# A change to a kernel

A Trainium2 kernel in Tile for eight cores. Each change is traced through the code before it is run; then its result is given, and at the end why.

## The inputs

From the reference program:

~~~python
D_MODEL = 1024
BATCH = 1
SEQ = 128
DEPTH = 1
DEC_BATCH = 1
DEC_SEQ = 512
PAST_LEN = 128
GRID_W = 64
EPS = 1e-6
POOL_WIDTH = 256
POOL_GROUPS = 4
POOL_WINDOWS = (2, 4, 8, 16)
HYENA_WIDTH = 256
HYENA_BANDS = 16
HYENA_EMB = 1 + 2 * HYENA_BANDS
HYENA_FFN = 64
SCONV_WIDTH = 256
NA_HEADS = 8
NA_HEAD_DIM = 64
NA_WIDTH = NA_HEADS * NA_HEAD_DIM
NA_ROWS = 8
NA_COLS = 16
QBLK_COLS = 16
KBLK_COLS = 32
CTX_QBLK = 128
N_BRANCH = 4
IN_WIDTH = POOL_WIDTH + 3 * HYENA_WIDTH + 3 * SCONV_WIDTH + 3 * NA_WIDTH
MOE_GROUPS = 4
MOE_EXPERTS_PER_GROUP = 8
MOE_TOP_K = 2
MOE_D_FF = 256
kernel_name = 'hybrid_dit_step'
~~~

The reference program's inputs, by name, type and shape, before any split over the cores:

~~~text
x_prompt: bfloat16 [1, 128, 1024]
x_sample: bfloat16 [1, 512, 1024]
cache_k: bfloat16 [1, 1, 128, 8, 64]
cache_v: bfloat16 [1, 1, 128, 8, 64]
c: bfloat16 [1, 1024]
c_ctx: bfloat16 [1024]
w_ada: bfloat16 [1, 1024, 6144]
b_ada: bfloat16 [1, 6144]
norm_mix: bfloat16 [1, 1024]
w_in: bfloat16 [1, 1024, 3328]
w_gate: bfloat16 [1, 1024, 4096]
b_gate: bfloat16 [1, 4096]
pool_w: bfloat16 [1, 4, 64, 64]
pool_scale: bfloat16 [1, 256]
hyena_conv: bfloat16 [1, 3, 768]
hyena_f1: bfloat16 [1, 33, 64]
hyena_fb1: bfloat16 [1, 64]
hyena_f2: bfloat16 [1, 64, 64]
hyena_fb2: bfloat16 [1, 64]
hyena_f3: bfloat16 [1, 64, 256]
hyena_freq: bfloat16 [1, 64]
hyena_decay: bfloat16 [1, 256]
hyena_bias: bfloat16 [1, 256]
sconv_w: bfloat16 [1, 3, 256]
na_rpb: bfloat16 [1, 8, 15, 31]
w_br_a: bfloat16 [1, 256, 1024]
w_br_b: bfloat16 [1, 256, 1024]
w_br_c: bfloat16 [1, 256, 1024]
w_br_d: bfloat16 [1, 512, 1024]
w_out: bfloat16 [1, 1024, 1024]
norm_ffn: bfloat16 [1, 1024]
w_route_group: bfloat16 [1, 1024, 4]
b_route_group: bfloat16 [1, 4]
w_route_exp: bfloat16 [1, 4, 1024, 8]
b_route_exp: bfloat16 [1, 4, 8]
w_e_gate: bfloat16 [1, 4, 8, 1024, 256]
w_e_up: bfloat16 [1, 4, 8, 1024, 256]
w_e_down: bfloat16 [1, 4, 8, 256, 1024]
norm_final: bfloat16 [1024]
~~~

## The kernel

This version passes the check below. Parts that the changes do not touch are left out, as marked.

~~~python
import numpy as np
import ml_dtypes
from concourse import mybir, bass
from concourse.libnrt import PhysicalAddress, get_dma_mask_from_physical, logical_to_physical_core_id
BF = mybir.dt.bfloat16
F32 = mybir.dt.float32
I32 = mybir.dt.int32
AF = mybir.ActivationFunctionType
ALU = mybir.AluOpType
AX = mybir.AxisListType
ALLC = ("core_a", "core_b", "hbm")
GRP = [list(range(8))]
EPS = 1e-6
NTOK = 640
SHIFTS = (0, -8, -8, -16)
def input_shard_spec():
    return {
        "cache_k": (None, None, None, ALLC, None),
        "cache_v": (None, None, None, ALLC, None),
        "na_rpb": (None, ALLC, None, None),
        "pool_w": (None, ("core_a", "core_b"), None, "hbm"),
        "pool_scale": (None, ALLC),
        "hyena_f3": (None, None, ALLC),
        "hyena_decay": (None, ALLC),
        "hyena_bias": (None, ALLC),
        "sconv_w": (None, None, ALLC),
        "w_br_a": (None, None, ALLC),
        "w_br_b": (None, None, ALLC),
        "w_br_c": (None, None, ALLC),
        "w_br_d": (None, None, ALLC),
        "w_e_gate": (None, ("core_a", "core_b"), "hbm", None, None),
        "w_e_up": (None, ("core_a", "core_b"), "hbm", None, None),
        "w_e_down": (None, ("core_a", "core_b"), "hbm", None, None),
    }
def _bf(a):
    return np.ascontiguousarray(a).astype(ml_dtypes.bfloat16)
def _dft(L):
    n = 3 * L // 2
    half = n // 2
    k = np.arange(half) + 0.5
    t = np.arange(L)
    ang = 2 * np.pi * np.outer(t, k) / n
    fwd = np.concatenate([np.cos(ang), np.sin(ang)], axis=1)
    ang2 = 2 * np.pi * np.outer(k, t + L // 2) / n
    inv = np.concatenate([np.cos(ang2), np.sin(ang2)], axis=0) * (2.0 / n)
    return fwd, inv
def _ztab(L):
    t = np.arange(L, dtype=np.float64)
    w = (2.0 * np.pi / L) * t
    bands = np.linspace(1e-4, 15, 16)
    return np.concatenate([(t / (L - 1))[:, None], np.cos(w[:, None] * bands), -np.sin(w[:, None] * bands)], axis=-1)
def _consts():
    c = {}
    ident = np.eye(128)
    tri = np.zeros((128, 80))
    for p in range(80):
        tri[:p, p] = 1.0
    ones = np.ones((128, 128))
    iota = np.tile(np.arange(128)[None, :], (128, 1))
    fold = np.zeros((128, 144))
    fold[np.arange(128), 64 + np.arange(128) % 16] = 1.0
    c["misc"] = _bf(np.concatenate([ident, tri, ones, iota, fold], axis=1))
    fs, gs = _dft(512)
    fp, gpp = _dft(128)
    c["fs"] = _bf(fs.reshape(4, 128, 768).transpose(1, 0, 2).reshape(128, -1))
    c["gs"] = _bf(gs.reshape(6, 128, 512).transpose(1, 0, 2).reshape(128, -1))
    gpt = np.zeros((128, 2, 128))
    gpt[:96] = gpp.reshape(2, 96, 128).transpose(1, 0, 2)
    c["fgp"] = _bf(np.concatenate([fp, gpt.reshape(128, 256)], axis=1))
    c["zt"] = np.ascontiguousarray(np.concatenate([_ztab(128), _ztab(512)], axis=0).T).astype(np.float32)
    dist = np.zeros((128, 5))
    dist[:, 0] = -np.abs(np.arange(128) - 64) / 64.0
    for j in range(4):
        dist[:, 1 + j] = -np.abs(np.arange(128) + 128 * j - 256) / 256.0
    f32c = np.zeros((128, 8))
    f32c[:, 0:5] = dist
    f32c[:, 5] = 640 + np.arange(128)
    f32c[:, 6] = -0.5
    f32c[:, 7] = -640 - np.arange(128)
    c["f32c"] = f32c.astype(np.float32)
    mask = np.zeros((16, 8, 4, 8, 32), np.float32)
    for n in range(4):
        kcs = 16 * n + SHIFTS[n]
        for i in range(16):
            qc = 16 * n + i
            ws = min(max(qc - 8, 0), 48)
            for j in range(32):
                kc = kcs + j
                if not (ws <= kc < ws + 16):
                    mask[i, :, n, :, j] = -1e30
    c["mask"] = _bf(mask.reshape(128, 1024))
    pa = np.zeros((4, 128, 11, 128))
    for g, win in enumerate((2, 4, 8, 16)):
        def amat(L):
            t = np.arange(L)
            lo = np.clip(t - win // 2, 0, L)
            hi = np.clip(t - win // 2 + win, 0, L)
            a = np.zeros((L, L))
            for x in range(L):
                a[lo[x]:hi[x], x] = 1.0 / (hi[x] - lo[x])
                a[x, x] -= 1.0
            return a
        pa[g, :, 0] = amat(128)
        a = amat(512)
        b = 1
        for j in range(4):
            for k in (j - 1, j, j + 1):
                if 0 <= k < 4:
                    pa[g, :, b] = a[k * 128:(k + 1) * 128, j * 128:(j + 1) * 128]
                    b += 1
    c["pool"] = _bf(pa.reshape(4, 128, 11 * 128))
    vals = np.zeros((80, 8, 4, 5))
    for r in range(8):
        vals[:, r, :, 0] = 80 * r
    vals[:, :, :, 1] = np.arange(80)[:, None, None]
    vals[:, :, :, 4] = 1.0
    c["vals"] = _bf(vals.reshape(80, 160))
    return c
def kernel(tc, ins, outs):
    nc = tc.nc
    sp, ac, gp, ve, pe = nc.sync, nc.scalar, nc.gpsimd, nc.vector, nc.tensor
    C = {k: nc.inline_tensor(v, name="cst_" + k).ap() for k, v in _consts().items()}
    def I(name):
        a = ins[name]
        return a.ap() if hasattr(a, "ap") and callable(a.ap) else a[:]
    pid = nc.sync.partition_id()
    with tc.sbuf_pool(name="sb", bufs=1) as sb, tc.sbuf_pool(name="wk", bufs=2) as wk, \
            tc.psum_pool(name="psa", bufs=4) as psa, tc.psum_pool(name="pst", bufs=2) as pst, \
            tc.psum_pool(name="pss", bufs=2) as pss:
        _body(tc, nc, ins, outs, C, pid, sb, wk, psa, pst, pss)
def _chip_plan(node):
    phys = [logical_to_physical_core_id(k, node) for k in range(128)]
    out = {}
    for k, ph in enumerate(phys):
        first = k - k % 8
        root = phys[first]
        masks = [get_dma_mask_from_physical(p, root) for p in phys[first + 1:first + 8]]
        mask = get_dma_mask_from_physical(ph, root) if k % 8 else 0
        out[ph] = (k % 8, root, mask, sum(m.bit_count() for m in masks))
    return out
def _body(tc, nc, ins, outs, C, pid, sb, wk, psa, pst, pss):
    sp, ac, gp, ve, pe = nc.sync, nc.scalar, nc.gpsimd, nc.vector, nc.tensor
    ds = bass.ds
    TAGS = {"wo": "b1", "yx": "b1", "yfa": "b1", "junk2": "b12", "xg2": "b11", "xn2": "b7", "xgt2": "b12", "xgt3": "b13", "xt": "b2", "wgu2": "b2", "hT": "b3", "sel": "b3", "x2": "b11", "wcat": "b16", "wed2": "b16", "x1": "hn0", "kva": "zt", "wad2": "b4", "adb": "b4",
            "ht0": "ht", "ht1": "ht", "hct": "ht", "hr0": "hr", "hr1": "hr", "zt1": "hr", "yt": "hn0", "fs": "b5", "yda": "b5", "weu3": "b5",
            "gs": "b6", "wed3": "b6", "wgt": "b7", "weg3": "b7", "mask": "b8", "h2": "b8", "dhi": "b9", "zrow": "b9",
            "wad1": "b10", "G2": "b10", "y3a": "b11", "prod": "b12", "yf": "b12", "gt": "b13", "mo": "b13",
            "s3": "b14", "nlb": "b9", "hn0": "hn0", "poolc": "b15"}
    def T(shape, dt, name):
        return sb.tile(shape, dt, name=name, tag=TAGS.get(name, name))
    def W(shape, dt, tag, bufs=None):
        return wk.tile(shape, dt, name=tag, tag=tag) if bufs is None else wk.tile(shape, dt, name=tag, tag=tag, bufs=bufs)
    def PA():
        return psa.tile([128, 512], F32, name="pa", tag="pa")
    def PT():
        return pst.tile([128, 1024], BF, name="pt", tag="pt")
    def PS():
        return pss.tile([128, 512], F32, name="psm", tag="psm")
    def act(out, in_, func, **kw):
        return ac.activation(out, in_, func, **kw)
    gate_i = [0]
    def after(ap):
        g = nc.dram_tensor(f"gate{gate_i[0]}", [1, 1], ap.dtype)
        gate_i[0] += 1
        sp.dma_start(out=g.ap(), in_=ap)
    crow = T([26, 128], BF, "crow")
    frow = T([3, 64], BF, "frow")
    misc = T([128, 608], BF, "misc")
    ident = misc[:, 0:128]
    tri = misc[0:80, 128:208]
    ones = misc[:, 208:336]
    iota = misc[:, 336:464]
    fold = misc[:, 464:608]
    wad1 = T([128, 8, 256], BF, "wad1")
    wada = ins["w_ada"][0].rearrange("(k p) e -> p k e", p=128)
    xt = T([128, 5, 1024], BF, "xt")
    xs = ins["x_sample"][0].rearrange("(r c) d -> c r d", c=64)
    f32c = T([128, 8], F32, "f32c")
    win = ins["w_in"][0].rearrange("(k p) e -> p k e", p=128)
    wcat = T([128, 8, 448], BF, "wcat")
    w0, w1, w2, w3 = wcat[:, :, 0:128], wcat[:, :, 128:256], wcat[:, :, 256:352], wcat[:, :, 352:448]
    grp = pid // 2
    prow = T([16, 128], BF, "prow")
    zt = T([33, 640], F32, "zt")
    hf1 = T([33, 64], BF, "hf1")
    hf2 = T([64, 64], BF, "hf2")
    hf3 = T([64, 32], BF, "hf3")
    dec = T([128, 32], BF, "dec")
    wad2 = T([128, 8, 512], BF, "wad2")
    bad2 = T([8, 128], BF, "bad2")
    identf = T([128, 128], F32, "identf")
    rpad = T([16, 64], BF, "rpad")
    rpd = nc.dram_tensor("rpd", [18, 64], BF)
    bias = T([128, 4, 256], BF, "bias")
    mask = T([128, 4, 256], BF, "mask")
    rpe = nc.dram_tensor("rpe", [3, 16, 15, 32], BF)
    ckd = T([128, 128], BF, "ckd")
    cv = T([128, 64], BF, "cv")
    fs = T([128, 4, 768], BF, "fs")
    fgp = T([128, 448], BF, "fgp")
    poolc = T([128, 11, 128], BF, "poolc")
    poolw = T([128, 32], BF, "poolw")
    wgt = T([128, 8, 4, 128], BF, "wgt")
    wgs = ins["w_gate"][0].rearrange("(k p) (b c) -> p k b c", p=128, b=4)
    gs = T([128, 6, 512], BF, "gs")
    hp = T([96, 644], BF, "hp")
    zc = T([32, 644], BF, "zc")
    def bcast(out_ap, in_ap, **kw):
        with tc.collective(replica_groups=GRP, shared_outs=[out_ap], sems=1) as cc:
            (r,) = cc.sems
            inc = cc.remote_dma_broadcast_einops(out_ap, in_ap, remote_sem=r, **kw)
            cc.wait_inc(r, inc, acquire=[out_ap])
    def warm(n):
        pw = PA()
        for i in range(n):
            pe.matmul(pw[:], lhsT=ident, rhs=xt[:, 1, 0:512], start=True, stop=True)
    E = mybir.EngineType
    man = tc.manual_schedule(engines={E.SP, E.PE, E.Activation, E.DVE, E.Pool})
    man.__enter__()
    ve.memset(prow[:], 0.0)
    ac.dma_start(out=crow[0:8, :], in_=ins["c"][0].rearrange("(k p) -> k p", p=128))
    ac.dma_start(out=crow[8:16, :], in_=ins["c_ctx"].ap().rearrange("(k p) -> k p", p=128))
    ac.dma_start(out=crow[18:26, :], in_=ins["norm_mix"][0].rearrange("(k p) -> k p", p=128))
    gp.memset(rpad[:], 0.0)
    gp.dma_start(out=rpad[0:15, 16:47], in_=ins["na_rpb"][0, 0])
    gp.dma_start(out=frow[0:1, :], in_=ins["hyena_freq"].ap())
    gp.dma_start(out=frow[1:2, :], in_=ins["hyena_fb1"].ap())
    gp.dma_start(out=frow[2:3, :], in_=ins["hyena_fb2"].ap())
    gp.dma_start(out=hf1[:], in_=ins["hyena_f1"][0])
    gp.dma_start(out=f32c[:], in_=C["f32c"])
    gp.dma_start(out=rpd[1:17, :], in_=rpad[:])
    gp.dma_start(out=hf2[:], in_=ins["hyena_f2"][0])
    gp.dma_start(out=hf3[:], in_=ins["hyena_f3"][0])
    gp.dma_start(out=dec[:], in_=ins["hyena_decay"][0].partition_broadcast(128))
    sp.dma_start(out=misc[:], in_=C["misc"])
    for j in range(4):
        sp.dma_start(out=xt[:, 1 + j, :], in_=xs[16 * j:16 * j + 16])
    sp.dma_start(out=xt[:, 0, :], in_=ins["x_prompt"][0])
    sp.dma_start(out=crow[16:18, :], in_=ins["b_ada"][0][ds(pid * 256, 256)].rearrange("(j p) -> j p", p=128))
    sp.dma_start(out=wad1[:], in_=wada[:, :, ds(pid * 256, 256)])
    sp.dma_start(out=zt[:], in_=C["zt"])
    sp.dma_start(out=w0[:, :, 0:64], in_=win[:, :, ds(pid * 64 + 1792, 64)])
    sp.dma_start(out=w0[:, :, 64:128], in_=win[:, :, ds(pid * 64 + 2304, 64)])
    MAGIC = 12582912.0
    sil = T([16, 128], BF, "sil")
    act(sil[:], crow[0:16, :], AF.Silu)
    ss = T([128, 6], F32, "ss")
    ve.memset(ss[:, 5:6], 0.0)
    junk = T([128, 1024], BF, "junk")
    junk2 = T([128, 1024], BF, "junk2")
    for j in (1, 3, 0):
        act(junk[:], xt[:, j, :], AF.Square, accum_out=ss[:, j:j + 1])
    pt = PT()
    pe.transpose(pt[:, 0:16], sil[:], ident[0:16, 0:16])
    pe.transpose(pt[:, 16:42], crow[:], ident[0:26, 0:26])
    scT = T([128, 16], BF, "scT")
    prA = T([128, 16], F32, "prA")
    ve.scalar_tensor_tensor(out=junk2[:], in0=xt[:, 2, :], scalar=1.0, in1=xt[:, 2, :], op0=ALU.mult, op1=ALU.mult, accum_out=ss[:, 2:3])
    ve.tensor_copy(out=scT[:], in_=pt[:, 0:16])
    ve.tensor_copy(out=prA[:, 0:10], in_=pt[:, 32:42])
    scv = scT[:].rearrange("p (m k) -> p k m", m=2)
    ve.scalar_tensor_tensor(out=junk2[:], in0=xt[:, 4, :], scalar=1.0, in1=xt[:, 4, :], op0=ALU.mult, op1=ALU.mult, accum_out=ss[:, 4:5])
    pt = PT()
    pe.transpose(pt[0:64, 0:3], frow[:], ident[0:3, 0:3])
    msx = T([128, 5], F32, "msx")
    ve.tensor_scalar(out=msx[:], in0=ss[:, 0:5], scalar1=1.0 / 1024, scalar2=EPS, op0=ALU.mult, op1=ALU.add)
    rstd = T([128, 5], F32, "rstd")
    gp.tensor_tensor(out=rstd[:], in0=msx[:], in1=f32c[:, 6:7].to_broadcast([128, 5]), op=ALU.pow)
    prF = T([64, 3], F32, "prF")
    ve.tensor_copy(out=prF[:], in_=pt[0:64, 0:3])
    hf1f = T([33, 64], F32, "hf1f")
    ve.tensor_copy(out=hf1f[:], in_=hf1[:])
    hf2f = T([64, 64], F32, "hf2f")
    ve.tensor_copy(out=hf2f[:], in_=hf2[:])
    fsc = T([64, 1], F32, "fsc")
    ve.tensor_scalar(out=fsc[:], in0=prF[:, 0:1], scalar1=1.0 / (2 * np.pi), scalar2=None, op0=ALU.mult)
    fbs = T([64, 2], F32, "fbs")
    ve.tensor_mul(out=fbs[:], in0=prF[:, 1:3], in1=fsc[:].to_broadcast([64, 2]))
    dhi = T([128, 5, 128], BF, "dhi")
    dlo = T([128, 5, 128], BF, "dlo")
    def diag(t, j, r):
        ve.tensor_scalar(out=t[:, j, :], in0=ident, scalar1=r[:, j:j + 1], scalar2=None, op0=ALU.mult)
# ... lines 283 to 285 left out
    ve.tensor_copy(out=rhi[:], in_=rstd[:])
    ve.tensor_sub(out=rlo[:], in0=rstd[:], in1=rhi[:])
# ... lines 288 to 293 left out
    for j in range(2):
        ve.tensor_scalar(out=adm[:, j, :], in0=pa[:, 2 * j:2 * j + 2], scalar1=prA[:, j:j + 1], scalar2=None, op0=ALU.add)
    for j in (1, 2, 3, 4, 0):
        if j != 1:
# ... lines 298 to 303 left out
    ve.scalar_tensor_tensor(out=geff[:], in0=adv[:, 8:16, :], scalar=1.0,
                            in1=prA[:, 2:10].unsqueeze(2).to_broadcast([128, 8, 2]), op0=ALU.add, op1=ALU.mult)
    def filt_mm(w, h):
        pS = PA()
        pP = PS()
        pe.matmul(pS[0:64, :], lhsT=w[:], rhs=h[:, 128:640], start=True, stop=True)
        pe.matmul(pP[0:64, 0:128], lhsT=w[:], rhs=h[:, 0:128], start=True, stop=True)
        return pS, pP
# ... lines 312 to 361 left out
    sp.dma_start(out=xo[16:80, :], in_=ins["x_sample"][0][ds(pid * 64, 64)])
    gp.tensor_scalar(out=rr[:], in0=tt[:], scalar1=MAGIC, scalar2=MAGIC, op0=ALU.add, op1=ALU.subtract)
    gp.tensor_sub(out=tt[:], in0=tt[:], in1=rr[:])
    gp.memset(hp[:], 0.0)
    gp.memset(zc[:], 0.0)
    hT = T([128, 8, 640], BF, "hT")
    for k in range(8):
# ... lines 369 to 373 left out
        if k % 2 == 0:
            ve.tensor_scalar(out=hT[:, k, 128:640], in0=pa[:], scalar1=geff[:, k, 0:1], scalar2=adv[:, k, 0:1], op0=ALU.mult, op1=ALU.add)
        else:
            act(hT[:, k, 128:640], pa[:], AF.Identity, scale=geff[:, k, 0:1], bias=adv[:, k, 0:1])
    act(hn0[:], tt[:], AF.Sin, scale=6.2831852)
    for kk in range(2):
# ... lines 380 to 385 left out
        for k4 in range(4):
            k = kk * 4 + k4
            if kk == 0:
                ve.tensor_scalar(out=hT[:, k, 0:128], in0=pa[:, k4 * 128:(k4 + 1) * 128], scalar1=geff[:, k, 1:2], scalar2=adv[:, k, 1:2], op0=ALU.mult, op1=ALU.add)
            else:
                act(hT[:, k, 0:128], pa[:, k4 * 128:(k4 + 1) * 128], AF.Identity, scale=geff[:, k, 1:2], bias=adv[:, k, 1:2])
    edec = T([128, 5, 32], F32, "edec")
    zrow = T([128, 1024], BF, "zrow")
    yD = nc.dram_tensor("yD", [768, 1024], BF)
# ... lines 395 to 428 left out
    def proj(wt, m, part="SP", bufs=None):
        pS, pP = bufs or (PA(), PS())
        for k in range(8 if "S" in part else 0):
            pe.matmul(pS[0:m, :], lhsT=wt[:, k, 0:m], rhs=hT[:, k, 128:640], start=(k == 0), stop=(k == 7))
        for k in range(8 if "P" in part else 0):
            pe.matmul(pP[0:m, 0:128], lhsT=wt[:, k, 0:m], rhs=hT[:, k, 0:128], start=(k == 0), stop=(k == 7))
        return pS, pP
    q2 = T([128, 640], BF, "q2")
    k2 = T([128, 640], BF, "k2")
    def qk_out(sl, p):
        ve.tensor_scalar(out=q2[0:64, sl], in0=p[0:64], scalar1=0.125, scalar2=None, op0=ALU.mult)
        ve.scalar_tensor_tensor(out=q2[64:128, sl], in0=p[0:64], scalar=0.125, in1=q2[0:64, sl], op0=ALU.mult, op1=ALU.subtract)
        act(k2[64:128, sl], p[64:128], AF.Copy)
        act(k2[0:64, sl], p[64:128], AF.Copy)
    pS, pP = proj(w0, 128, "S")
    qk_out(slice(128, 640), pS[:, :])
    pS2, pP2 = filt_mm(hf2f, hn0)
    tt2 = T([64, 640], F32, "ht1")
# ... lines 447 to 450 left out
    proj(w0, 128, "P", (pS, pP))
    qk_out(slice(0, 128), pP[:, 0:128])
    ve.tensor_scalar(out=rr2[:], in0=tt2[:], scalar1=MAGIC, scalar2=MAGIC, op0=ALU.add, op1=ALU.subtract)
    ve.tensor_sub(out=tt2[:], in0=tt2[:], in1=rr2[:])
    act(hn1[:], tt2[:], AF.Sin, scale=6.2831852)
# ... lines 456 to 459 left out
    ve.tensor_copy(out=vp[:, 0:128], in_=pP[:, 0:128])
# ... lines 461 to 466 left out
    ve.tensor_copy(out=ck2[:], in_=pt[:, 0:128])
    ve.tensor_copy(out=prT[:], in_=pt[:, 128:144])
# ... lines 469 to 473 left out
    def S(n):
# ... lines 475 to 485 left out
        ve.tensor_reduce(out=nmx[:], in_=pa[:, 0:w], axis=AX.X, op=ALU.max, negate=True)
        P = W([128, 384], BF, "P", bufs=3)
# ... lines 488 to 490 left out
    def SM(n):
        w, P, sm = st[n]
        rc = W([128, 1], F32, "rc", bufs=5)
        ve.reciprocal(out=rc[:], in_=sm[:])
        ve.tensor_scalar(out=P[:, 0:w], in0=P[:, 0:w], scalar1=rc[:], scalar2=None, op0=ALU.mult)
    def TR(n):
        w, P, sm = st[n]
        ptt = PT()
        for c in range(w // 128):
            pe.transpose(ptt[:, c * 128:(c + 1) * 128], P[:, c * 128:(c + 1) * 128], ident)
        PTt = W([128, 384], BF, "PTt", bufs=3)
        act(PTt[:, 0:w], ptt[:, 0:w], AF.Copy)
        st[n] = PTt
    def PV(n):
        PTt = st[n]
        po = PS()
        if n < 0:
            pe.matmul(po[0:64, 0:128], lhsT=Vt[:, 8, :], rhs=PTt[:, 0:128], start=True, stop=True)
            act(yd[:, 0:128], po[0:64, 0:128], AF.Copy)
            return
        pe.matmul(po[0:64, 0:128], lhsT=cv[:], rhs=PTt[:, 0:128], start=True, stop=False)
        for h in range(2):
            pe.matmul(po[0:64, 0:128], lhsT=Vt[:, 2 * n + h, :], rhs=PTt[:, 128 + h * 128:256 + h * 128], start=False, stop=(h == 1))
        act(yd[:, 128 + 128 * n:256 + 128 * n], po[0:64, 0:128], AF.Copy)
    def tperm(ap):
        return ap.rearrange("p (c r) -> p r c", r=8)
    def tnat(ap):
        return ap.rearrange("p (r c) -> p r c", r=8)
    pS, pP = proj(w2, 96)
    ve.tensor_add(out=bias[:], in0=bias[:], in1=mask[:])
# ... lines 521 to 523 left out
    ve.tensor_copy(out=hp[:, 1:129], in_=pP[0:96, 0:128])
# ... lines 525 to 551 left out
    ve.tensor_scalar(out=hct[:], in0=hp[:, 1:643], scalar1=prT[0:96, 5:6], scalar2=None, op0=ALU.mult)
    S(1)
    bg2 = T([128, 4], F32, "bg2")
    ve.tensor_scalar(out=bg2[:], in0=prT[:, 0:4], scalar1=0.5, scalar2=None, op0=ALU.mult)
    gt = T([128, 4, 640], BF, "gt")
    def gate_mm(b):
        return (b,) + proj(wgt[:, :, b, :], 128)
    def gate_act(g):
        b, pS, pP = g
        act(gt[:, b, 128:640], pS[:], AF.Tanh, scale=0.5, bias=bg2[:, b:b + 1])
        act(gt[:, b, 0:128], pP[:, 0:128], AF.Tanh, scale=0.5, bias=bg2[:, b:b + 1])
# ... lines 563 to 567 left out
    ve.tensor_mul(out=hfl[:], in0=pf[:, 0:160].rearrange("p (j c) -> p j c", j=5), in1=edec[:])
# ... lines 569 to 572 left out
    PV(0)
    ve.scalar_tensor_tensor(out=hct[:], in0=hp[:, 0:642], scalar=prT[0:96, 4:5], in1=hct[:], op0=ALU.mult, op1=ALU.add)
    SM(1)
    ve.scalar_tensor_tensor(out=hc[:], in0=hp[:, 2:644], scalar=prT[0:96, 6:7], in1=hct[:], op0=ALU.mult, op1=ALU.add)
    u = T([32, 642], BF, "u")
    ve.tensor_mul(out=u[:], in0=hc[32:64, :], in1=hc[64:96, :])
# ... lines 579 to 583 left out
    ve.tensor_copy(out=un[:], in_=pt[:, 0:160].rearrange("p (a b) -> p a b", a=5))
# ... lines 585 to 591 left out
    ve.reciprocal(out=hin[:], in_=pn1[:, 0:64])
    SM(2)
    y3 = T([32, 3, 640], BF, "y3")
    ve.tensor_mul(out=zc[:, 131:643], in0=s3[64:96, 128:640], in1=s3[0:32, 128:640])
    ve.tensor_mul(out=zc[:, 1:129], in0=s3[64:96, 0:128], in1=s3[0:32, 0:128])
# ... lines 597 to 599 left out
    gate_act(g)
    ve.scalar_tensor_tensor(out=zt1[:], in0=zc[:, 0:642], scalar=prT[0:32, 7:8], in1=zt1[:], op0=ALU.mult, op1=ALU.add)
    ve.scalar_tensor_tensor(out=zt1[:], in0=zc[:, 2:644], scalar=prT[0:32, 9:10], in1=zt1[:], op0=ALU.mult, op1=ALU.add)
    PV(1)
    TR(2)
# ... lines 605 to 613 left out
    ve.tensor_mul(out=Hs[:, 0], in0=pa[:, 0:192].rearrange("p (a c) -> p a c", c=32), in1=hin[:, 32:64].unsqueeze(1).to_broadcast([128, 6, 32]))
    ve.tensor_mul(out=Hp[:, 0], in0=pa[0:96, 192:256].rearrange("p (a c) -> p a c", c=32), in1=hin[0:96, 0:32].unsqueeze(1).to_broadcast([96, 2, 32]))
# ... lines 616 to 646 left out
    ve.tensor_mul(out=t1[:], in0=uv, in1=Hs[:, 0])
    ve.tensor_mul(out=t2[:], in0=uv, in1=Hs[:, 1])
    ve.tensor_mul(out=t1p[:], in0=uvp, in1=Hp[:, 0])
    ve.tensor_mul(out=t2p[:], in0=uvp, in1=Hp[:, 1])
    ve.tensor_sub(out=Ys[:, 0:3, :], in0=t1[:, 0:3, :], in1=t1[:, 3:6, :])
    ve.tensor_add(out=Ys[:, 3:6, :], in0=t2[:, 0:3, :], in1=t2[:, 3:6, :])
    ve.tensor_sub(out=Yp[:, 0, :], in0=t1p[:, 0, :], in1=t1p[:, 1, :])
    ve.tensor_add(out=Yp[:, 1, :], in0=t2p[:, 0, :], in1=t2p[:, 1, :])
# ... lines 655 to 661 left out
    ve.tensor_copy(out=adf[:], in_=pa[:, 0:8].rearrange("p (j m) -> p m j", m=2))
    ve.tensor_mul(out=tperm(y3[:, 2, 128:640]), in0=tnat(s3[32:64, 128:640]), in1=tnat(zt1[:, 130:642]))
    ve.tensor_mul(out=y3[:, 2, 0:128], in0=s3[32:64, 0:128], in1=zt1[:, 0:128])
# ... lines 665 to 675 left out
    for ft in range(2):
        pe.matmul(pi2[0:32, 0:128], lhsT=Yp[:, ft, :], rhs=fgp[0:96, 192 + ft * 128:320 + ft * 128], start=(ft == 0), stop=(ft == 1))
    yt = T([32, 640], F32, "yt")
    for (o, uo, p) in ((128, 130, pi1[0:32, :]), (0, 0, pi2[0:32, 0:128])):
        n = 512 if o else 128
        ve.scalar_tensor_tensor(out=yt[:, o:o + n], in0=u[:, uo:uo + n], scalar=prT[0:32, 11:12], in1=p, op0=ALU.mult, op1=ALU.add)
        if o:
            ve.tensor_mul(out=tperm(y3[:, 1, 128:640]), in0=tnat(yt[:, 128:640]), in1=tnat(hc[0:32, 130:642]))
        else:
            ve.tensor_mul(out=y3[:, 1, 0:128], in0=yt[:, 0:128], in1=hc[0:32, 0:128])
    g = gate_mm(2)
    gate_act(g)
    pr = PS()
    pe.transpose(pr[0:8, 0:128], adf[:].rearrange("p m j -> p (m j)"), identf[:])
    adr = T([8, 128], BF, "adr")
    ve.tensor_add(out=adr[:], in0=pr[0:8, 0:128], in1=bad2[:])
    g = gate_mm(3)
    gate_act(g)
    adD = nc.dram_tensor("adD", [2, 8, 512], BF)
    wr36 = T([128, 8, 36], BF, "wr36")
    gp.tensor_copy(out=wr36[:, :, 0:4], in_=wrg[:])
    for g_ in range(4):
        gp.tensor_copy(out=wr36[:, :, 4 + 8 * g_:12 + 8 * g_], in_=wr[:, g_])
    y3a = T([128, 2, 3, 640], BF, "y3a")
    yda = T([128, 4, 640], BF, "yda")
    kva = T([128, 8, 128], BF, "kva")
    with tc.collective(replica_groups=GRP, shared_outs=[y3a[:], yda[:], adD.ap()], sems=3) as cc:
        r1, r2, r3 = cc.sems
        i2 = cc.remote_dma_broadcast_einops(yda[:], yd[:], remote_sem=r2, repeat="R (p q) f -> S (R p) q f", sizes=dict(q=4))
        i1 = cc.remote_dma_broadcast_einops(y3a[:], y3[:], remote_sem=r1, repeat="R (p q) b f -> S (R p) q b f", sizes=dict(q=2))
        i3 = cc.remote_dma_broadcast_einops(adD.ap().rearrange("m r (j f) -> m r j f", j=4), adr[:], remote_sem=r3, repeat="R (m j) f -> S m R j f", sizes=dict(m=2))
        cc.wait_inc(r2, i2, acquire=[yda[:]])
        cc.wait_inc(r1, i1, acquire=[y3a[:]])
        cc.wait_inc(r3, i3, acquire=[adD.ap()])
    after(y3[0:1, 1, 0:1])
    for j in range(1, 5):
        sp.dma_start(out=yD[j * 128:(j + 1) * 128, :], in_=zrow[:])
    adb = T([80, 4, 1024], BF, "adb")
    sp.dma_start(out=adb[0:16].rearrange("p a b -> p (a b)"), in_=adD[1].flatten().partition_broadcast(16))
    sp.dma_start(out=adb[16:80].rearrange("p a b -> p (a b)"), in_=adD[0].flatten().partition_broadcast(64))
    mT = T([128, 8, 80], BF, "mT")
    prod = T([128, 4, 640], BF, "prod")
    def br_mm(b, o, n):
        pa = PA()
        nq = 4 if b == 3 else 2
        for q in range(nq):
            rhs = yda[:, q, o:o + n] if b == 3 else y3a[:, q, b, o:o + n]
            pe.matmul(pa[:, 0:n], lhsT=wbr[b][:, q, :], rhs=rhs, start=(q == 0), stop=(q == nq - 1))
        ve.scalar_tensor_tensor(out=prod[:, b, o:o + n], in0=gt[:, b, o:o + n], scalar=1.0, in1=pa[:, 0:n], op0=ALU.add, op1=ALU.mult)
    br_mm(3, 128, 512)
    br_mm(3, 0, 128)
    for b in range(3):
        br_mm(b, 0, 128)
    for b in range(3):
        br_mm(b, 128, 512)
    pm = PS()
    for b in range(4):
        pe.matmul(pm[:, 0:128], lhsT=ident, rhs=prod[:, b, 0:128], start=(b == 0), stop=(b == 3))
    act(mT[:, :, 0:16], pm[:, 0:128].rearrange("p (s t) -> p s t", s=8), AF.Copy, scale=0.5)
    pa = PA()
    for b in (3, 0, 1, 2):
        pe.matmul(pa[:], lhsT=ident, rhs=prod[:, b, 128:640], start=(b == 3), stop=(b == 2))
    act(mT[:, :, 16:80], pa[:].rearrange("p (c r) -> p r c", r=8), AF.Copy, scale=0.5)
    after(mT[0:1, 0, 16:17])
    list(load_expert(0))
    ld1 = load_expert(1)
    next(ld1)
    next(ld1)
    G2 = T([80, 1024], F32, "G2")
    ve.tensor_scalar(out=nfb[:], in0=nfb[:], scalar1=32.0, scalar2=None, op0=ALU.mult)
    ve.scalar_tensor_tensor(out=G2[:], in0=adb[:, 2, :], scalar=1.0, in1=nfb[:], op0=ALU.add, op1=ALU.mult)
    mall = T([128, 8, 80], BF, "mall")
    bcast(mall[:], mT[:], rearrange="R p S t -> S p R t")
    warm2 = PA()
    for i in range(8):
        pe.matmul(warm2[:], lhsT=ident, rhs=prod[:, 0, 0:512], start=True, stop=True)
    x1 = T([80, 1024], F32, "x1")
    ss2 = T([80, 4], F32, "ss2")
    ve.memset(ss2[:, 3:4], 1024.0 * EPS)
    xg2 = T([80, 1024], F32, "xg2")
    QS = (slice(0, 512), slice(512, 768), slice(768, 1024))
    for i, sl in enumerate(QS):
        pa = PA()
        w = sl.stop - sl.start
        for r in range(8):
            pe.matmul(pa[0:80, 0:w], lhsT=mall[:, r, :], rhs=wo[:, r, sl], start=(r == 0), stop=(r == 7))
        ve.tensor_mul(out=x1[:, sl], in0=pa[0:80, 0:w], in1=adb[:, 0, sl])
        ve.tensor_add(out=x1[:, sl], in0=x1[:, sl], in1=xo[:, sl])
        act(junk[0:80, sl], x1[:, sl], AF.Square, accum_out=ss2[:, i:i + 1])
        if i == 0:
            gp.tensor_mul(out=xg2[:, sl], in0=x1[:, sl], in1=G2[:, sl])
    ve.tensor_mul(out=xg2[:, QS[1]], in0=x1[:, QS[1]], in1=G2[:, QS[1]])
    def rms(name, s2):
        a = T([80, 1], F32, name + "a")
        ve.tensor_reduce(out=a[:], in_=s2, axis=AX.X, op=ALU.add)
        cq = T([80, 1], F32, name + "c")
        gp.tensor_tensor(out=cq[:], in0=a[:], in1=f32c[0:80, 6:7], op=ALU.pow)
        return cq
    def warm_pe(n):
        pw = PA()
        for i in range(n):
            pe.matmul(pw[:], lhsT=ident, rhs=wbr[3][:].rearrange("p a b -> p (a b)"), start=True, stop=True)
    warm_pe(14)
    rs2 = rms("r2", ss2[:])
    h2 = T([80, 1024], BF, "h2")
    h2T = T([128, 8, 80], BF, "h2T")
    ve.tensor_mul(out=xg2[:, QS[2]], in0=x1[:, QS[2]], in1=G2[:, QS[2]])
    h2v = h2[:].rearrange("t (p k) -> t k p", k=8)
    pt = PT()
    for hf in range(2):
        sl = slice(hf * 512, hf * 512 + 512)
        ve.scalar_tensor_tensor(out=h2[:, sl], in0=xg2[:, sl], scalar=rs2[:], in1=adb[:, 1, sl], op0=ALU.mult, op1=ALU.add)
    for k in range(8):
        pe.transpose(pt[:, k * 80:(k + 1) * 80], h2v[:, k, :], ident[0:80, 0:80])
    act(h2T[:], pt[:, 0:640].rearrange("p (k t) -> p k t", k=8), AF.Copy)
    hD = nc.dram_tensor("hD", [640, 1024], BF)
    cmb = T([80, 32], F32, "cmb")
    cma = T([80, 8, 4], F32, "cma")
    with tc.collective(replica_groups=GRP, shared_outs=[hD.ap(), cma[:], kva[:]], sems=3) as cc:
        r1, r2, r4 = cc.sems
        i1 = cc.remote_dma_broadcast_einops(hD.ap(), h2[:], remote_sem=r1, repeat="R p f -> S (R p) f")
        warm_pe(3)
        pl = PS()
        pe.matmul(pl[0:80, 0:36], lhsT=ones[0:1, 0:80], rhs=br[:], start=True, stop=False)
        for k in range(8):
            pe.matmul(pl[0:80, 0:36], lhsT=h2T[:, k, :], rhs=wr36[:, k, :], start=False, stop=(k == 7))
        lg = pl
        ngm = T([80, 1], F32, "ngm")
        ve.tensor_reduce(out=ngm[:], in_=lg[0:80, 0:4], axis=AX.X, op=ALU.max, negate=True)
        ge = T([80, 4], F32, "ge")
        gsum = T([80, 1], F32, "gsum")
        gm = T([80, 4], F32, "gm")
        ve.tensor_scalar(out=gm[:], in0=lg[0:80, 0:4], scalar1=ngm[:], scalar2=0.0, op0=ALU.add, op1=ALU.is_lt)
        elm = T([80, 32], F32, "elm")
        ve.scalar_tensor_tensor(out=elm[:].rearrange("p (g e) -> p g e", g=4), in0=gm[:].unsqueeze(2).to_broadcast([80, 4, 8]), scalar=-1e30,
                                in1=lg[0:80, 4:36].rearrange("p (g e) -> p g e", g=4), op0=ALU.mult, op1=ALU.add)
        act(ge[:], lg[0:80, 0:4], AF.Exp, bias=ngm[:], accum_out=gsum[:])
        m8 = T([80, 8], F32, "m8")
        ve.max(out=m8[:], in_=elm[:])
        nm1 = T([80, 1], F32, "nm1")
        ve.tensor_scalar(out=nm1[:], in0=m8[:, 0:1], scalar1=-1.0, scalar2=None, op0=ALU.mult)
        ee = T([80, 32], F32, "ee")
        e2 = T([80, 1], F32, "e2")
        act(e2[:], m8[:, 1:2], AF.Exp, bias=nm1[:])
        act(ee[:], elm[:], AF.Exp, bias=nm1[:])
        den = T([80, 1], F32, "den")
        ve.scalar_tensor_tensor(out=den[:], in0=e2[:], scalar=1.0, in1=gsum[:], op0=ALU.add, op1=ALU.mult)
        rden = T([80, 1], F32, "rden")
        ve.reciprocal(out=rden[:], in_=den[:])
        ve.scalar_tensor_tensor(out=cmb[:], in0=elm[:], scalar=m8[:, 1:2], in1=ee[:], op0=ALU.is_ge, op1=ALU.mult)
        ve.tensor_scalar(out=cmb[:], in0=cmb[:], scalar1=rden[:], scalar2=None, op0=ALU.mult)
        i2 = cc.remote_dma_broadcast_einops(cma[:], cmb[:].rearrange("p (s e) -> p s e", s=8), remote_sem=r2, rearrange="R p S e -> S p R e")
        i4 = cc.remote_dma_broadcast_einops(kva[:], kv[:], remote_sem=r4, repeat="R p f -> S p R f")
        cc.wait_inc(r1, i1, acquire=[hD.ap()])
        cc.wait_inc(r2, i2, acquire=[cma[:]])
        cc.wait_inc(r4, i4, acquire=[kva[:]])
    ac.preload_act_table(AF.Silu)
    after(cma[0:1, 0, 0:1])
    list(ld1)
    ld2 = load_expert(2)
    next(ld2)
    mk = T([80, 36], BF, "mk")
    ve.memset(mk[:, 32:36], 0.0)
    cmf = cma[:].rearrange("p r e -> p (r e)")
    ve.tensor_scalar(out=mk[:, 0:32], in0=cmf, scalar1=0.0, scalar2=None, op0=ALU.is_gt)
    pq = PS()
    pe.matmul(pq[0:80, 0:36], lhsT=tri, rhs=mk[:], start=True, stop=False)
    for r in range(8):
        pe.matmul(pq[0:80, 4 * (r + 1):36].rearrange("p (r e) -> p r e", e=4), lhsT=ones[0:80, 0:80],
                  rhs=mk[:, 4 * r:4 * r + 4].unsqueeze(1).to_broadcast([80, 8 - r, 4]), start=False, stop=(r == 7))
    mk0 = T([80, 32], F32, "mk0")
    ve.tensor_scalar(out=mk0[:], in0=cmf, scalar1=0.0, scalar2=1000.0, op0=ALU.is_le, op1=ALU.mult)
    ve.tensor_copy(out=vals[:, :, :, 2], in_=cma[:])
    ve.tensor_sub(out=vals[:, :, :, 3], in0=cma[:], in1=vals[:, :, :, 2])
    pos = T([80, 32], F32, "pos")
    posb = T([80, 32], BF, "posb")
    ve.tensor_add(out=posb[:], in0=pq[0:80, 0:32], in1=mk0[:])
    sela = T([80, 4, 8, 128], BF, "sel")
    def select(e):
        ve.tensor_tensor(out=sela[:, e], in0=iota[0:80, :].unsqueeze(1).to_broadcast([80, 8, 128]),
                         in1=posb[:].rearrange("p (r e) -> p r e", e=4)[:, :, e].unsqueeze(2).to_broadcast([80, 8, 128]), op=ALU.is_equal)
    def index_mm(e):
        pi = PS()
        for r in range(8):
            pe.matmul(pi[:, 0:5], lhsT=sela[:, e, r, :], rhs=vals[:, r, e, :], start=(r == 0), stop=(r == 7))
        return pi
    def fetch(e, pi, it=None, xg=None):
        iva = (it or it1)[0]
        ve.tensor_copy(out=iva[:, e, :], in_=pi[:, 0:5])
        ig = W([128, 1], I32, "ig", bufs=4)
        ve.tensor_add(out=ig[:], in0=iva[:, e, 0:1], in1=iva[:, e, 1:2])
        if xg is None:
            xg = (W([128, 1024], BF, "xg", bufs=2) if e < 2 else T([128, 1024], BF, f"xgt{e}"))[:]
        gp.indirect_dma_start(out=xg, out_offset=None, in_=hD.ap(), in_offset=bass.IndirectOffsetOnAxis(ap=ig[:, :1], axis=0))
        return xg
    def islots(n):
        return (T([128, 4, 5], F32, "iva" + n), T([128, 4], F32, "idf" + n), T([128, 4], I32, "isc" + n), T([128, 4], F32, "wsl" + n))
    it1 = islots("1")
    it2 = islots("2")
    yx = T([128, 5, 1024], BF, "yx")
    def slots(it=None):
        iva, idf, isc, wsl = it or it1
        ve.scalar_tensor_tensor(out=idf[:], in0=iva[:, :, 0], scalar=f32c[:, 5:6], in1=iva[:, :, 1], op0=ALU.add, op1=ALU.add)
        ve.scalar_tensor_tensor(out=isc[:], in0=iva[:, :, 4], scalar=f32c[:, 7:8], in1=idf[:], op0=ALU.mult, op1=ALU.add)
        ve.tensor_add(out=wsl[:], in0=iva[:, :, 2], in1=iva[:, :, 3])
    def gather_T(xg, xgT=None):
        if xgT is None:
            xgT = W([128, 8, 128], BF, "xgT")[:]
        pts = []
        for h in range(2):
            pt = PT()
            for k in range(4):
                pe.transpose(pt[:, k * 128:(k + 1) * 128], xg[:, (4 * h + k) * 128:(4 * h + k + 1) * 128], ident)
            pts.append(pt)
        ve.tensor_copy(out=xgT[:, 0:4], in_=pts[0][:, 0:512].rearrange("p (k c) -> p k c", k=4))
        act(xgT[:, 4:8], pts[1][:, 0:512].rearrange("p (k c) -> p k c", k=4), AF.Copy)
        return xgT
    def gate_up(e, xgT, mid=None, hid=None):
        pg = PA()
        for f in range(4):
            if f == 2 and mid is not None:
                mid()
            wt = weg[e] if f < 2 else weu[e]
            for k in range(8):
                pe.matmul(pg[:, f * 128:(f + 1) * 128], lhsT=wt[:, k, (f % 2) * 128:(f % 2) * 128 + 128], rhs=xgT[:, k, :], start=(k == 0), stop=(k == 7))
        sg = W([128, 256], BF, "sg")
        act(sg[:], pg[:, 0:256], AF.Silu)
        if hid is None:
            hid = W([128, 2, 128], BF, "hid")[:]
        ve.tensor_mul(out=hid.rearrange("p a b -> p (a b)"), in0=sg[:], in1=pg[:, 256:512])
        return hid
    def down(e, hid, it=None):
        iva, idf, isc, wsl = it or it1
        ye = W([128, 1024], BF, "ye")
        for hf in range(2):
            pd = PA()
            for f in range(2):
                pe.matmul(pd[:], lhsT=hid[:, f, :], rhs=wed[e][:, f, hf * 512:hf * 512 + 512], start=(f == 0), stop=(f == 1))
            if hf == 0:
                ve.tensor_scalar(out=ye[:, 0:512], in0=pd[:], scalar1=wsl[:, e:e + 1], scalar2=None, op0=ALU.mult)
            else:
                act(ye[:, 512:1024], pd[:], AF.Copy, scale=wsl[:, e:e + 1])
        gp.indirect_dma_start(out=yD.ap(), out_offset=bass.IndirectOffsetOnAxis(ap=isc[:, e:e + 1], axis=0), in_=ye[:], in_offset=None, compute_op=ALU.add)
    d = [None] * 4
    xT = [None] * 4
    hd = [None] * 4
    select(0)
    warm_pe(2)
    p0 = index_mm(0)
    d[0] = fetch(0, p0)
    select(1)
    cntf = T([1, 4], F32, "cntf")
    ve.tensor_copy(out=cntf[:], in_=pq[0:1, 32:36])
    ve.tensor_add(out=pos[:], in0=pq[0:80, 0:32], in1=mk0[:])
    cmx = T([1, 1], I32, "cmx")
    ve.tensor_reduce(out=cmx[:], in_=cntf[0:1, :], axis=AX.X, op=ALU.max)
    warm_pe(4)
    p1 = index_mm(1)
    d[1] = fetch(1, p1)
    select(2)
    after(sela[0:1, 2, 7, 127:128])
    list(ld2)
    warm_pe(4)
    p2 = index_mm(2)
    d[2] = fetch(2, p2)
    warm_pe(2)
    xT[0] = gather_T(d[0])
    select(3)
    after(d[1][0:1, 0:1])
    ld3 = load_expert(3)
    next(ld3)
    after(d[2][0:1, 0:1])
    list(ld3)
    def nxt(e):
        if e > 0:
            down(e - 1, hd[e - 1])
        else:
            p3 = index_mm(3)
        if e < 3:
            xT[e + 1] = gather_T(d[e + 1])
        if e == 0:
            d[3] = fetch(3, p3)
            slots()
    with tc.collective(replica_groups=GRP, shared_outs=[yx[:]], sems=3) as cc:
        for e in range(4):
            hd[e] = gate_up(e, xT[e], lambda: nxt(e))
            if e == 1:
                after(hd[1][0:1, 0, 0:1])
                nlb = T([80, 1024], BF, "nlb")
                sp.dma_start(out=nlb[:], in_=ins["norm_final"].ap().partition_broadcast(80))
                sp.dma_start(out=outs[2][0, 0], in_=kva[:, :, 0:64])
                sp.dma_start(out=outs[3][0, 0], in_=kva[:, :, 64:128])
        down(3, hd[3])
        ve.tensor_scalar(out=nlb[:], in0=nlb[:], scalar1=32.0, scalar2=None, op0=ALU.mult)
        warm_pe(8)
        engs = (E.PE, E.Activation, E.DVE, E.Pool, E.SP)
        cnt = nc.values_load(cmx[0:1, 0:1], engines=engs, min_val=0, max_val=640)
        with tc.If(cnt > 128):
            with tc.For_i(0, 4):
                ve.tensor_scalar(out=pos[:], in0=pos[:], scalar1=-128.0, scalar2=None, op0=ALU.add)
                ve.tensor_copy(out=posb[:], in_=pos[:])
                for e in range(4):
                    select(e)
                    xe = fetch(e, index_mm(e), it2)
                    slots(it2)
                    down(e, gate_up(e, gather_T(xe)), it2)
        warm_pe(18)
        rs = cc.sems
        for i, sl in enumerate(QS):
            inc = cc.remote_dma_broadcast_einops(yx[:, :, sl], yD[0:640, sl], remote_sem=rs[i], rearrange="R (S c j) f -> S (R j) c f", sizes=dict(c=5, j=16))
        for i, sl in enumerate(QS):
            cc.wait_inc(rs[i], inc, acquire=[yx[:, :, sl]])
    ss3 = T([80, 4], F32, "ss3")
    ve.memset(ss3[:, 3:4], 1024.0 * EPS)
    x2 = T([80, 1024], F32, "x2")
    yf = T([80, 1024], BF, "yf")
    xn2 = T([80, 1024], F32, "xn2")
    for i, sl in enumerate(QS):
        pa = PA()
        w = sl.stop - sl.start
        for c in range(5):
            pe.matmul(pa[0:80, 0:w], lhsT=fold[:, 64 - 16 * c:144 - 16 * c], rhs=yx[:, c, sl], start=(c == 0), stop=(c == 4))
        ve.tensor_mul(out=x2[:, sl], in0=pa[0:80, 0:w], in1=adb[:, 3, sl])
        ve.tensor_add(out=x2[:, sl], in0=x2[:, sl], in1=x1[:, sl])
        act(junk[0:80, sl], x2[:, sl], AF.Square, accum_out=ss3[:, i:i + 1])
        if i < 2:
            gp.tensor_mul(out=xn2[:, sl], in0=x2[:, sl], in1=nlb[:, sl])
    rs3 = rms("r3", ss3[:])
    ve.tensor_mul(out=xn2[:, QS[2]], in0=x2[:, QS[2]], in1=nlb[:, QS[2]])
    act(yf[:, 0:384], xn2[:, 0:384], AF.Copy, scale=rs3[:])
    ve.tensor_scalar(out=yf[:, 384:1024], in0=xn2[:, 384:1024], scalar1=rs3[:], scalar2=None, op0=ALU.mult)
    yfa = T([80, 8, 1024], BF, "yfa")
    plans = [_chip_plan(0), _chip_plan(1)]
    with tc.collective(replica_groups=GRP, shared_outs=[yfa[:]], sems=1) as cc:
        (r,) = cc.sems
        cc.wait_entry_barrier(synchronizes=[yfa[:]])
        for arm in tc.SwitchCoreId([E.Pool], n=128 if plans[0] == plans[1] else 512):
            rank, root, mask, total = plans[arm.node_id_4 & 1][arm.pa.phys]
            if rank == 0:
                cc.wait_inc(r, total, acquire=[yfa[:]])
            else:
                pa_ = PhysicalAddress.from_phys(root)
                cc.remote_dma(yfa[:, rank, :], yf[:], remote_sem=r, pid=pa_.pnc, routing_id=pa_.rid, dma_engine_mask=mask)
    oc = outs[0][0].rearrange("(r p) d -> p r d", r=8)
    ol = outs[1][0].rearrange("(r p) d -> p r d", r=8)
    with tc.If(pid == 0):
        sp.dma_start(out=oc[:, 0], in_=yf[0:16])
        sp.dma_start(out=ol[:, 0], in_=yf[16:80])
        sp.dma_start(out=oc[:, 1:8], in_=yfa[0:16, 1:8])
        sp.dma_start(out=ol[:, 1:8], in_=yfa[16:80, 1:8])
    man.__exit__(None, None, None)
~~~

## The check

Each version is built for the chip and then run in the instruction-level simulator with its race detector on. The run must end, and the outputs must be finite and agree with the reference within bounds. A version can fail by a data race, a semaphore race, a deadlock, NaN or inf, wrong values, a read of memory that it has not written, or a refusal by the build. The simulator fills memory that was never written with NaN and refuses most reads of bytes that still belong to an earlier tile. Tile gives a tile its slot at its first write; tiles of one tag take their slots in the order in which the code first writes them, while other ready work may be reordered; a deadlock over slots is found when the kernel is built.

## Change 1, to the kernel above

~~~diff
--- before.py
+++ after.py
@@ -56,7 +56,7 @@
     for p in range(80):
         tri[:p, p] = 1.0
     ones = np.ones((128, 128))
-    iota = np.tile(np.arange(128)[None, :], (128, 1))
+    iota = np.tile(np.where(np.arange(128) < 40, np.arange(128), 30000)[None, :], (128, 1))
     fold = np.zeros((128, 144))
     fold[np.arange(128), 64 + np.arange(128) % 16] = 1.0
     c["misc"] = _bf(np.concatenate([ident, tri, ones, iota, fold], axis=1))
@@ -970,9 +970,9 @@
         warm_pe(8)
         engs = (E.PE, E.Activation, E.DVE, E.Pool, E.SP)
         cnt = nc.values_load(cmx[0:1, 0:1], engines=engs, min_val=0, max_val=640)
-        with tc.If(cnt > 128):
+        with tc.If(cnt > 40):
             with tc.For_i(0, 4):
-                ve.tensor_scalar(out=pos[:], in0=pos[:], scalar1=-128.0, scalar2=None, op0=ALU.add)
+                ve.tensor_scalar(out=pos[:], in0=pos[:], scalar1=-40.0, scalar2=None, op0=ALU.add)
                 ve.tensor_copy(out=posb[:], in_=pos[:])
                 for e in range(4):
                     select(e)
~~~

### Trace

1. Hunk one alters columns 40 to 127 of the `iota` constant from 40..127 to 30000. It lands in `misc[:, 336:464]` (bf16, 128 columns, same shape) and is read by `select`. Hunk two lowers the `tc.If` threshold on `cnt` from 128 to 40. Hunk three changes the step taken from `pos` per loop trip from 128 to 40. No tag, bank, semaphore or shape changes.

2. Values of `iota`. `_bf` rounds 30000 to bf16: between 16384 and 32768 the spacing is 128, so it becomes 29952 or 30080, finite either way. Can `posb` equal it? `posb` is the token's rank within its expert (0..639), plus 1000 when the token is not routed there. The largest is about 1640, so columns 40..127 never match. Other readers of `iota` in the printed text: only `select`. `misc` offsets are unchanged: 128+80+128+128+144 = 608.

3. bf16 exactness of `posb`. Ranks up to 256 are exact; larger ones round to even integers or coarser, which stay at or above 256. The columns now compared are 0..39, so a rounded value of 256 or more cannot match. In the loop `pos` is F32 and exact, then copied to `posb`; values in 0..39 are exact, as are small negatives. Unrouted entries: 1000+rank−40·t, at least 840 after four trips. No false match.

4. Coverage. The first pass takes ranks 0..39. Loop trips t=1..4 subtract 40 each and take 40..79, 80..119, 120..159, 160..199. Total 200 per expert, against 128·5 = 640 before. Does any expert on any core exceed 200? There are 640 tokens, top 2 of 8 experts inside one top group of 4: 1280 assignments over 32 experts, a mean of 40. Within a group holding G tokens, an expert gets on average G/4. Exceeding 200 needs a strongly skewed router: for a balanced group of 160 the ceiling is 160, since an expert is chosen at most once per token. Only a group above 200 tokens can cause it. The inputs are drawn at random; the context and sample tokens carry different modulation, and the group bias `br` could skew groups, but an expert above 200 is five times the mean. The printed lines do not bound it, so this stays a possible loss.

5. With mean 40 the maximum count over four experts will almost surely exceed 40 on each core, so `tc.If(cnt > 40)` is taken where it perhaps was not before. Is the body sound when executed? `pos` is written by `ve.tensor_add(out=pos[:], in0=pq[0:80, 0:32], in1=mk0[:])` in the first pass, before the If. `cnt` is the maximum of `cntf`, copied from `pq[0:1, 32:36]`. Columns 32..35 collect every core's `mk` through the r loop: at r=0 the range 4:36 takes block 0 into blocks 1..8, and r=7 adds the last. Row 0 of the `tri` part adds zero, because `mk[:, 32:36]` is zero. So `cnt` is the full count.

6. Tiles inside the loop. `sela` uses tag "sel" and is still live: its tag partner `hT` came earlier. `it2` tiles are first written in the body; `fetch` writes `iva[:, e, :]`. `slots(it2)` runs after each `fetch` and reads all four e. On trip one with e=0, `iva[:, 1:4]` of `it2` has not been written. Is that a NaN read? `idf`, `isc` and `wsl` cover all columns, so unwritten slots 1..3 yield NaN there, but `down(e, ..., it2)` uses only column e, which is valid. Is the conversion of NaN to I32 `isc` harmful, or is the unwritten read refused? The check lists "a read of memory that it has not written" as a failure, and NaN on the way as another.

7. Could earlier code have written those slots? `it2 = islots("2")` gives tags "iva2", "idf2", "isc2", "wsl2", not in TAGS, so each has its own bytes and no earlier writer in the printed lines. The `slots()` call on `it1` sits after `fetch(3, p3)`, when all four columns exist, which contrasts with the loop. In the base the branch needs a count above 128, so it may never have run.

8. Neighbouring hazards of step 5. Empty slots: `vals` column 4 sums to 0, so `isc` becomes 640+p, the spare rows of `yD`, and index 0 is gathered; weight 0. Columns 40..127 take this route. Spare rows reach 767, inside 768. Scatter indices stay unique.

9. Weights in the loop: `wed2` shares "b16" with `wcat`, `weg3` "b7" with `wgt`, and `xn2` shares "b7" but is written after the loop. The loop reads `weg`, `weu` and `wed` again; later owners of the bytes (`xn2`, `yf`) are written after the collective, so the loop's reads stay ahead of them in the order of the code. The load itself is in `load_expert`, partly left out. For e of 2 and 3, `fetch` writes a fresh `xgt2` or `xgt3` tile whose predecessor was last read by `gather_T` in the first pass.

10. Ordering of the accumulations. Each token meets one core's `yD` through at most two experts, in separate scatters, all issued by `gp.indirect_dma_start` on `yD`. The DMA page of the Trainium skill warns that accumulates on the same bytes need a semaphore wait; Tile tracks `yD` accesses and supplies it, inside the loop too. The final `remote_dma_broadcast_einops(yx..., yD[0:640, sl])` follows the If and reads the same tensor.

11. Step 6 corrected in weight: the stale columns are confined. `isc` and `wsl` columns 1..3 are rewritten by the next `slots(it2)` before the `down` that uses them, since `fetch(e)` has then filled `iva[:, e]`. No NaN reaches `ye` or an index in use. Whether the checker objects to the partial read itself is not settled by the printed lines; elementwise NaN in unused columns leaves the outputs finite.

12. Weighing: the split into 40-slot passes is consistent across constant, threshold and step, and reproduces the same sums while no expert exceeds 200 tokens. The riskiest new access is `slots(it2)` on unfilled columns, closed for the values by `isc[:, e:e + 1]` and `wsl[:, e:e + 1]`. After it ranks the 200 ceiling. The forecast is a pass, with real doubt from these two.

Verdict before the run: it passes the check (chance of passing: 57 in 100).

### Result

The version read memory that it had not written, or went out of bounds.

~~~text
concourse.bass_interp.WorkerFailure: Worker process crashed during simulation: 1 (exit code 1), 2 (exit code 1), 5 (exit code 1), 6 (exit code 1)
Worker 1 raised RuntimeError: Attempt to read data for sbuf tensor iva2_1230 (id: 179) accessed memory that's partially uninitialized
(The other workers' errors are in this exception's `raised`, and on stderr.)
~~~

## Trying a fix

Step 6 found this: `iva2` in the message is `it2[0]`, and at e=0 of trip one `slots(it2)` reads four columns with one written. The lowered threshold enters that branch. The tile needs initial values; step 4's 200-token ceiling also needs mending, by 15 trips: 40 + 15·40 = 640.

~~~diff
--- before.py
+++ after.py
@@ -873,4 +873,5 @@
     it1 = islots("1")
     it2 = islots("2")
+    ve.memset(it2[0][:], 0.0)
     yx = T([128, 5, 1024], BF, "yx")
     def slots(it=None):
@@ -972,5 +973,5 @@
         cnt = nc.values_load(cmx[0:1, 0:1], engines=engs, min_val=0, max_val=640)
         with tc.If(cnt > 40):
-            with tc.For_i(0, 4):
+            with tc.For_i(0, 15):
                 ve.tensor_scalar(out=pos[:], in0=pos[:], scalar1=-40.0, scalar2=None, op0=ALU.add)
                 ve.tensor_copy(out=posb[:], in_=pos[:])
~~~

The memset fills all of `iva2` before the branch, so every column that `slots(it2)` reads is defined, and each `down` still uses a column just fetched. Fifteen trips cover every rank; unrouted entries stay at 400 or more, so none matches. The risk is the loop itself, which may hide a second fault in a race or in slots reused across trips. The memset adds no tile, so space is unchanged, and a pass is likely. Chance of passing: 77 in 100.

The patched version passed the check.

The run confirms that no unwritten operand that the check refuses is left, on the paths that it took; the patched version was not run on a chip. The memset defines the bytes before the branch. It changes no value that a `down` uses, so it only quiets the check. It gives up only that `ve.memset`, run even where the branch is not taken, and the 15 trips add eleven loop passes. No run tested either hunk alone, so that the longer loop was needed is not proven.

## Why change 1 failed

The rule that decides comes from the check's text and the result: a VectorE read of unwritten SBUF bytes is refused, whether or not the results are used. The unsliced call also stands in the passing kernel, where the higher threshold likely kept the body from running; the counts are not printed.

On a chip the stale columns would only produce unused entries: `down` takes `wsl[:, e:e + 1]` and `isc[:, e:e + 1]`, and each column is recomputed after its own `fetch`. By the code, only the checker objects.

The trace in hindsight. Steps 6 and 7 found the read. Step 11 then argued from use, "No NaN reaches `ye`", and called the checker's objection "not settled by the printed lines". Step 12 closed the read on the same ground. The check, as printed, lists "a read of memory that it has not written" as a failure, without exempting unused results; together with step 5's mean of 40 per expert, that sufficed to forecast this failure.

Step 9 is loose: of the two later owners it names for the weights' bytes, `xn2` does share "b7" with `weg3`, but `yf` shares "b12" with `xgt2`, which is not a weight. Step 6 misnames a tag: `TAGS` maps "sel" to "b3", which is why `hT` is its partner. Step 1 counts three hunks where the diff has two. Step 9 calls `load_expert` partly left out, but none of its definition is printed. Nothing turned on these.

The second doubt, the ceiling of 200 in step 4, is gone from the patched version, whose loop reaches rank 639. Its run therefore does not show whether an expert count above 200 occurs with these inputs.

To carry over. When a change makes a rarely taken branch run, check that every element its instructions read was written by then, since this checker refuses a partly unwritten SBUF operand of a VectorE instruction even where the extra results are never used.
